# A change to a kernel

A Trainium2 kernel in raw Bass. Each change is traced through the code before it is run; then its result is given, and at the end why.

## The inputs

From the reference program:

~~~python
D_MODEL = 1024
BATCH = 1
SEQ = 256
DEPTH = 2
MOBA_HEADS = 8
HEAD_DIM = D_MODEL // MOBA_HEADS
ROT_DIM = HEAD_DIM // 4
ROPE_THETA = 500000.0
MOBA_BLOCK = 256
MOBA_TOPK = 3
MOBA_Q_CHUNK = 32
DSA_HEADS = 8
DSA_KV_HEADS = 2
DSA_TOPK_MAX = 256
DSA_Q_CHUNK = 128
IDX_HEADS = 8
IDX_DIM = 64
IDX_ROT_DIM = IDX_DIM // 4
D_FF = -(-8 * D_MODEL // (3 * 256)) * 256
MOBA_W = MOBA_HEADS * HEAD_DIM
DSA_QW = DSA_HEADS * HEAD_DIM
DSA_KVW = DSA_KV_HEADS * HEAD_DIM
IDX_QW = IDX_HEADS * IDX_DIM
IN_SIZES = (MOBA_W, MOBA_W, MOBA_W, DSA_QW, DSA_KVW, DSA_KVW, IDX_QW, IDX_DIM, IDX_HEADS, D_MODEL, D_MODEL)
N_IN = 3 * MOBA_W + DSA_QW + 2 * DSA_KVW + IDX_QW + IDX_DIM + IDX_HEADS + 2 * D_MODEL
N_MOD = 6
NORM_EPS = 1e-6
NEG_INF = -1e30
kernel_name = "hybrid_moba_dsa_gated_block"
_drawn_inputs = setup_inputs
def setup_inputs(seed: int = 0) -> dict:
    key = jax.random.key(seed)
    ks = jax.random.split(key, 16)
    f32 = jnp.float32
    x = jax.random.normal(ks[0], (BATCH, SEQ, D_MODEL), f32)
    c = jax.random.normal(ks[1], (BATCH, D_MODEL), f32)
    offset = jax.random.randint(ks[2], (BATCH, 1), 0, 4096, dtype=jnp.int32)
    positions = (offset + jnp.arange(SEQ, dtype=jnp.int32)[None, :]).astype(jnp.int32)
    def nrm(k, shape, fan_in):
        return jax.random.normal(k, shape, f32) * (fan_in ** -0.5)
    def gain(k):
        return 1.0 + 0.05 * jax.random.normal(k, (DEPTH, D_MODEL), f32)
    return {
        "x": x,
        "c": c,
        "positions": positions,
        "w_ada": nrm(ks[3], (DEPTH, D_MODEL, N_MOD * D_MODEL), D_MODEL),
        "b_ada": 0.01 * jax.random.normal(ks[4], (DEPTH, N_MOD * D_MODEL), f32),
        "g_pre_mix": gain(ks[5]),
        "g_post_mix": gain(ks[6]),
        "w_in": nrm(ks[7], (DEPTH, D_MODEL, N_IN), D_MODEL),
        "w_out": nrm(ks[8], (DEPTH, D_MODEL, D_MODEL), D_MODEL),
        "g_pre_ffn": gain(ks[9]),
        "g_post_ffn": gain(ks[10]),
        "w_gate": nrm(ks[11], (DEPTH, D_MODEL, D_FF), D_MODEL),
        "w_up": nrm(ks[12], (DEPTH, D_MODEL, D_FF), D_MODEL),
        "w_down": nrm(ks[13], (DEPTH, D_FF, D_MODEL), D_FF),
    }
def setup_inputs(seed=0):
    import zlib
    import numpy as np
    out = dict(_drawn_inputs(seed))
    spreads = {}
    factors = {}
    for name, (base, spread) in spreads.items():
        noise = np.random.default_rng([zlib.crc32(name.encode()), seed]).standard_normal(out[name].shape)
        drawn = base * np.exp(spread * noise) if base else spread * noise
        out[name] = __import__('jax').numpy.asarray(drawn.astype(out[name].dtype))
    for name, factor in factors.items():
        out[name] = (out[name] * factor).astype(out[name].dtype)
    return out
~~~

## The kernel

This version passes the check below. Parts that the changes do not touch are left out, as marked.

~~~python
from contextlib import ExitStack
import numpy as np
import concourse.bass as bass
from concourse import mybir
P = 128
D = 1024
SEQ = 256
DEPTH = 2
TT = SEQ // P
KT = D // P
DH = 128
HALF = DH // 4 // 2
IH, IDH = 8, 64
IHALF = IDH // 4 // 2
FF = 2816
N_TOP = SEQ // 4
THETA = 500000.0
EPS = 1e-6
NEG = -1e30
TAKEN = -3e38
SCALE = DH ** -0.5
KV_HEADS = 2
UNIT = 2048
SMALL = IDH + IH
HALF_QI = IH * IDH // 2
FIRST_COLS = (SMALL + HALF_QI, HALF_QI)
N_CHUNK = 15
FIRST_HEAD = 3
HEAD_CHUNKS = ([(False, h) for h in range(4)] + [(True, 0), (False, 4), (True, 2), (False, 5)]
               + [(True, 4), (False, 6), (True, 6), (False, 7)])
N_FF = FF // 256
OUT_UNIT = 1 + 2 * (N_CHUNK - 1)
FFN_UNIT = OUT_UNIT + KT // 2
UNITS = FFN_UNIT + 3 * N_FF
RAW, RING = 3, 5
PIECE = 1024
PARTS = 6
ADA_RING = 2
PAIRS = KT // 2
FIRST_ORDER = (("scale", 0), ("unit", 0), ("small", 0), ("shift", 0), ("shift", 1), ("unit", 1),
# ... lines 41 to 43 left out
N_CONST = P + 3 * P + HALF
# ... lines 45 to 47 left out
ALU = mybir.AluOpType
ACT = mybir.ActivationFunctionType
SH1, SC1, GT1, SH2, SC2, GT2 = range(6)
def up_unit(j):
    return FFN_UNIT + (3 * j - 1 if j else 0)
def down_unit(j):
    return FFN_UNIT + (3 * j + 4 if j < N_FF - 1 else 3 * j + 2)
def chunk_units(l, c):
    if c > 1:
        return [2 * c - 1, 2 * c]
    return ([0, 2], [1])[c] if l == 0 else ([0, 1], [2])[c]
def unit_cols(l, u):
    return KT // 2 * FIRST_COLS[0] if u in chunk_units(l, 0) else UNIT
def two_pi_parts():
    rest, parts = 2 * np.pi, []
    for low in (9, 21, 33, 45):
        part = np.floor(rest * 2.0 ** low) / 2.0 ** low
        parts.append(float(part))
        rest -= part
    return parts
RSQRT_BITS = float(0x5F3759DF - 2 ** 22 - 2 ** 31)
NEWTON = 3
ROOT_K = 0.375 ** 0.5
ROUND = 1.5 * 2.0 ** 23
PI_IN = 3.1415925
SPLITS = {2: [u + RING for u in (0, 1, 2)], 3: [u + RING for u in (3, 4)]} \
    | {s: [u + RING for u in chunk_units(0, s - 1)] for s in range(4, N_CHUNK + 1)} \
    | {N_CHUNK + 1: [OUT_UNIT + RING]}
MADE = [p for l in range(DEPTH) for p in (
    (l, GT1), (l, SC2), (l, SH2), (l, GT2), (l + 1, SC1), (l + 1, SH1))][:PARTS * DEPTH - 2]
MIX_PIECES = {1: (2, 0)} | {s: (1, 1) for s in (2, 3, 4)} | {s: (1, 0) for s in (5, 6, 7)} \
    | {s: (1, 1) for s in range(8, 14)} | {14: (1, 0)}
FIRST_PIECES = MIX_PIECES | {1: (0, 0), 9: (2, 1), 13: (2, 1)}
MIX_TABLES = ((8, 12), (5, 11))
def mix_pieces(l, s):
    return (MIX_PIECES if l else FIRST_PIECES).get(s, (0, 0))
TOP_STEPS = range(5, 5 + N_TOP // 16)
def ffn_pieces(l):
    if l + 1 < DEPTH:
        return (0, 2, 3, 3, 3, 3, 3, 3, 2, 2, 0), (4, 8)
    return (1, 1, 1, 1, 1, 1, 1, 1, 0, 0, 0), (9,)
def up_splits(j):
    ahead = [OUT_UNIT + i + RING for i in (1, 2, 3)] if j == 0 else [down_unit(j - 2) + RING] if j > 1 else []
    return ahead, [up_unit(j) + RING, up_unit(j) + 1 + RING]
FIRST_FILL = (4, 5, 8)
FFN_FILL, TURN_FILL = 7, 1
NORMS = [(-1, False, "x", t) for t in range(TT)] + [n for l in range(DEPTH) for n in (
    (l, mid, of, t) for mid in (True, False) for t in range(TT) for of in ("yx" if mid or l + 1 < DEPTH else "y"))]
def squares(n, half=1):
    return n + 1 if n < TT else TT + 2 * (n - TT) + half + 1
def last_norm(n):
    return max((m for m in range(n) if NORMS[m][3] == NORMS[n][3]), default=None)
ATTENDED = [(dsa, h + b) for dsa, h in HEAD_CHUNKS for b in range(1 + dsa)]
HEADS = len(ATTENDED)
def hybrid_decoder_trunk(nc, x_in, c_in, pos_in, const_in, c_row, cols_in, scale_first, shift_first, w_ada, b_ada, gains, w_stream, out):
    with ExitStack() as ctx:
        def sb(name, shape, dt=F32):
            return ctx.enter_context(nc.sbuf_tensor(name, shape, dt))
        def sem(name):
            return ctx.enter_context(nc.semaphore(name))
        ps = ctx.enter_context(nc.psum_tensor("ps", [P, 8, 512], F32))
        QKT, SCO, PTB, OUT = 4, 5, 6, 7
        sb("to_whole_kilobytes", [P, 96])
        minus = sb("minus", [P, P], F32R)
        raw = sb("raw", [P, RAW, UNIT])
        w_hi = sb("w_hi", [P, RING, UNIT], F32R)
# ... lines 114 to 116 left out
        t_hi = sb("t_hi", [P, KT, SEQ], F32R)
# ... lines 118 to 122 left out
        scale_t, shift_t, gate_t, acc = (wide_t[:, i, :] for i in range(4))
        tables = (gate_t, scale_t, shift_t)
        pj = sb("pj", [P, 3, TT, 512])
        hbuf = pj[:, :, :, :].rearrange("p b t n -> p b (t n)")
# ... lines 127 to 153 left out
        cols = sb("cols", [P, 3, KT])
# ... lines 155 to 169 left out
        root = sb("root", [P, TT])
# ... lines 171 to 199 left out
        s_root = sem("root_taken")
# ... lines 201 to 212 left out
        s_act_hi = sem("act_hi_split")
        s_sq = sem("squares_summed")
# ... lines 215 to 227 left out
        s_dve = sem("dve_chain")
# ... lines 229 to 238 left out
        s_y = sem("sublayer_out")
# ... lines 240 to 254 left out
        N_MM, N_ROPE, N_QT, N_TURN, N_SPLIT = 2 * N_CHUNK, N_CHUNK, N_CHUNK - 2, 12 + 2 * N_FF, 12 + 2 * N_FF
# ... lines 256 to 259 left out
        def piece_at(n):
            return ada[:, n % ADA_RING, :], s_ada[n % ADA_RING], 16 * (n // ADA_RING + 1)
        def mm_no(c, t):
            return 2 * t + c + 1 if c < 2 else 2 * c + t + 1
        def turn_no(kind, i):
            return {"h1": -4, "mix": 0, "h2": 4, "m": 8}[kind] + i + 1
        def chunk_bank(l, c, t):
            return SCO if (l, c, t) == (0, 2, 0) else (c % 2) + 2 * t
        def mix_at(m, t, i):
            if i < 2:
                return m[:, i, :, :].rearrange("p k (t n) -> p (k t) n", t=TT)
            return t[:, 4 * (i - 2):4 * (i - 2) + 4, P:2 * P]
        def is_head(c):
            return FIRST_HEAD <= c < N_CHUNK
        def is_pair(c):
            return is_head(c) and HEAD_CHUNKS[c - FIRST_HEAD][0]
        def vhead(c, b=0):
            dsa, h = HEAD_CHUNKS[c - FIRST_HEAD]
            return ATTENDED.index((dsa, h + b))
        def last_head(c):
            return vhead(c, 1 if is_pair(c) else 0)
# ... lines 281 to 283 left out
        N_USED = len(used_units[0])
        def y_no(l, mid, t, half=1):
            return 2 * (4 * l + (0 if mid else 2) + t) + half + 1
        def xup_no(l, mid, t, half=1):
            return 2 * (4 * l + (0 if mid else 2) + t) + half + 1
        def wait_rstd(eng, n):
            eng.wait_ge(s_rstd, n + 1)
        def wait_multiplied(eng, U):
            l, u = U // UNITS, U % UNITS
            if u in used_units[l]:
                eng.wait_ge(s_used, l * N_USED + used_units[l].index(u) + 1)
            elif u < OUT_UNIT:
                c = [chunk_units(l, c)[-1] for c in range(N_CHUNK)].index(u)
                eng.wait_ge(s_mm, l * N_MM + mm_no(c, 1))
            elif u == FFN_UNIT - 1:
                eng.wait_ge(s_y, y_no(l, True, 1))
            elif u == UNITS - 1:
                eng.wait_ge(s_y, y_no(l, False, 1))
            else:
                j = [up_unit(j) + 1 for j in range(N_FF)].index(u)
# ... lines 304 to 306 left out
        def _(sp):
            pieces = [0]
            def load_unit(l, u):
                U = l * UNITS + u
                if U >= DEPTH * UNITS:
                    return
                if U >= RAW:
                    sp.wait_ge(s_lo, U - RAW + 1)
                n = unit_cols(U // UNITS, U % UNITS)
                sp.dma_start(raw[:, U % RAW, 0:n], w_stream[U // UNITS, U % UNITS, :, 0:n]).then_inc(s_raw[U % RAW], 16)
            def load_pieces(count):
                for _ in range(count):
                    n = pieces[0]
                    l, part = MADE[n // KT]
                    dst, landed, _ = piece_at(n)
                    if n >= ADA_RING:
                        sp.wait_ge(s_adause, n - ADA_RING + 1)
                    k = n % KT
                    sp.dma_start(dst, w_ada[l, k * P:(k + 1) * P, part * D:(part + 1) * D]).then_inc(landed, 16)
                    pieces[0] += 1
# ... lines 327 to 375 left out
        def _(pool):
            links = [0]
            def link(ins):
                ins.then_inc(s_pool, 1)
                links[0] += 1
                pool.wait_ge(s_pool, links[0])
            zeroed = [0]
            def seed(buf, l, part, landed):
                nc.gpsimd.memset(buf[:, :], 0.0).then_inc(s_zero, 1)
                zeroed[0] += 1
                pool.wait_ge(s_zero, zeroed[0])
                pool.dma_start(buf[0:1, :], b_ada[l:l + 1, part * D:(part + 1) * D]).then_inc(landed, 16)
            def reduce(n, i):
                pool.wait_ge(s_adause, KT * (n + 1))
                for half in range(2):
                    cols = slice(512 * half, 512 * half + 512)
                    nc.gpsimd.partition_all_reduce(acc[:, cols], tables[i][:, cols], P,
                                                   bass.bass_isa.ReduceOp.add).then_inc(s_reduced, 1)
                    pool.wait_ge(s_reduced, 2 * n + half + 1)
            def finish(n, i, l, which):
                reduce(n, i)
                pool.dma_start(tables[i][:, :], gains[which, l:l + 1, :].broadcast_to([P, D])).then_inc(s_gain, 16)
            def finish_shift(n, done):
                reduce(n, 2)
                nc.gpsimd.tensor_copy(shift_t[:, :], acc[:, :]).then_inc(s_shift, 1)
                pool.wait_ge(s_shift, done)
# ... lines 402 to 464 left out
        def _(act):
            def split_hi(l, u, part=None):
                U = l * UNITS + u
# ... lines 468 to 478 left out
            def copy_chunk(l, c, t):
                act.wait_ge(s_mm, l * N_MM + mm_no(c, t))
                src = ps[:, chunk_bank(l, c, t), :]
                if c < 2 and l:
                    act.wait_ge(s_turn, l * N_TURN + turn_no("h1", 3))
                if c == 0:
                    nc.scalar.activation(kiw[:, t, :], src[:, 0:SMALL], ACT.Copy)
# ... lines 486 to 508 left out
            def softmax_exp(l, v):
                n = l * HEADS + v
                act.wait_ge(s_ttr, n + 1)
                if n:
                    act.wait_ge(s_prT, n)
                if n > 1:
                    act.wait_ge(s_gated, n - 1)
                nc.scalar.activation(prob[:, 0:P], sx[:, 0:P], ACT.Exp, bias=nmax[:, v % 2, 0:1], scale=-1.0,
                                     accum_out=rsum[:, v % 2, 0:1])
                nc.scalar.activation(prob[:, P:3 * P], sx[:, P:3 * P], ACT.Exp, bias=nmax[:, v % 2, 1:2], scale=-1.0,
                                     accum_out=rsum[:, v % 2, 1:2]).then_inc(s_exp, 1)
            def copy_probT(l, v):
                act.wait_ge(s_prT, l * HEADS + v + 1)
                if v:
                    act.wait_ge(s_av, l * HEADS + v)
                else:
                    act.wait_ge(s_iacc, 4 * l + 4)
                nc.scalar.activation(probT, ps[:, PTB, 0:3 * P], ACT.Copy).then_inc(s_pT, 1)
            def copy_qkT(l, c):
                act.wait_ge(s_qT, l * N_QT + c - 1)
                if c == 2:
                    nc.scalar.activation(kbT[:, :], ps[:, QKT, :], ACT.Copy).then_inc(s_qkT, 1)
                    return
                if c > FIRST_HEAD:
                    act.wait_ge(s_sco, l * HEADS + last_head(c - 1) + 1)
                nc.scalar.activation(qkT[:, :], ps[:, QKT, :], ACT.Copy).then_inc(s_qkT, 1)
            def copy_index(l):
                act.wait_ge(s_iT, l * 3 + 1)
                nc.scalar.activation(kiT[:, :], ps[:, OUT, 0:SEQ], ACT.Copy).then_inc(s_iqk, 1)
                for i, bank in enumerate((QKT, PTB)):
                    act.wait_ge(s_iT, l * 3 + 2 + i)
                    nc.scalar.activation(region[:, 512 * i:512 * i + 512], ps[:, bank, :], ACT.Copy).then_inc(s_iqk, 1)
            def rectify(l, i):
                act.wait_ge(s_logit, 4 * l + i + 1)
                if i:
                    act.wait_ge(s_iacc, 4 * l + i)
                for b, bank in enumerate((SCO, OUT)):
                    ins = nc.scalar.activation(relu[:, b, :], ps[:, bank, 0:3 * P], ACT.Relu, scale=float(IDH) ** -0.5)
                ins.then_inc(s_relu, 1)
            def act_hi(l, kind, i, dst, src):
                act.wait_ge(s_turn, l * N_TURN + turn_no(kind, i))
                nc.scalar.activation(dst, src, ACT.Copy).then_inc(s_act_hi, 1)
            def h_hi(l, kind, t):
                for i in range(2):
                    act_hi(l, kind, 2 * t + i, t_hi[:, 4 * i:4 * i + 4, t * P:(t + 1) * P],
                           ps[:, PTB + i, :].rearrange("p (k n) -> p k n", k=4))
            def h_rest(l, kind):
                for i in range(2):
                    act.wait_ge(s_taken, 4 * l + (2 if kind == "h2" else 0) + i - 1)
                    nc.scalar.activation(t_lo[:, 4 * i:4 * i + 4, 0:P], ps[:, PTB + i, :].rearrange("p (k n) -> p k n", k=4),
                                         ACT.Copy).then_inc(s_act_lo, 1)
            def mix_hi(l, i):
                act_hi(l, "mix", i, mix_at(m_hi, t_hi, i), ps[:, QKT, :].rearrange("p (k n) -> p k n", k=4))
            def m_hi_split(l, j, t):
                if j > 1:
                    wait_multiplied(act, l * UNITS + down_unit(j - 2))
                act_hi(l, "m", 2 * j + t, m_hi[:, j % 2, :, t * P:(t + 1) * P],
                       ps[:, PTB + t, 0:256].rearrange("p (k n) -> p k n", k=2))
            def sum_squares(n):
                l, mid, of, t = NORMS[n]
                if l < 0:
                    act.wait_ge(s_x, 16)
                if n > 1:
                    wait_rstd(act, last_norm(n))
                if n:
                    act.wait_ge(s_sq, squares(n - 1))
                if l < 0:
                    nc.scalar.activation(ps[:, 0:2, :].rearrange("p b n -> p (b n)"), x[:, t, :], ACT.Square,
                                         scale=(2.0 * D) ** -0.5, accum_out=ssq[:, t, 0:1]).then_inc(s_sq, 1)
                    return
                for half in range(2):
                    cols = slice(512 * half, 512 * half + 512)
                    if of == "y":
                        act.wait_ge(s_y, y_no(l, mid, t, half))
                    else:
                        act.wait_ge(s_xup, xup_no(l, mid, t, half))
                    nc.scalar.activation(junk[:, cols], ps[:, 2 * t + half, :] if of == "y" else x[:, t, cols], ACT.Square,
                                         scale=float(D) ** -0.5, accum_out=ssq[:, t, half:half + 1]).then_inc(s_sq, 1)
                act.wait_ge(s_sq, squares(n))
                act.wait_ge(s_base, n - TT + 1)
                nc.scalar.activation(root[:, t:t + 1], ssq[:, t, 1:2], ACT.Sqrt, bias=base[:, t:t + 1]).then_inc(s_root, 1)
            def call_root(count):
                if count == 0:
                    act.wait_ge(s_ones, 1)
                else:
                    act.wait_ge(s_called, count)
                nc.scalar.activation(called[:, :], ones[:, 0:1], ACT.Sqrt).then_inc(s_called, 1)
            def border(l, mid):
                to, kind = (l, "h2") if mid else (l + 1, "h1")
                own = [n for n, norm in enumerate(NORMS) if norm[:2] == (l, mid)]
                for n in own:
                    if l >= 0 and NORMS[n][2:] == ("x", 1):
                        h_hi(to, kind, 0)
                        h_rest(to, kind)
                    sum_squares(n)
                if l >= 0 and to < DEPTH:
                    h_hi(to, kind, 1)
            def first_hi(k):
                act.wait_ge(s_first_cols, k + 1)
                if k > 1:
                    act.wait_ge(s_first_lo, k - 1)
                nc.scalar.activation(ffn_m[:, k % 2, :], ps[:, QKT + k % 4, 0:SEQ], ACT.Identity,
                                     bias=first_shift[:, 1, k:k + 1], scale=first_scale[:, k:k + 1]).then_inc(s_first_h, 1)
                act.wait_ge(s_first_h, k + 1)
                nc.scalar.activation(t_hi[:, k, :], ffn_m[:, k % 2, :], ACT.Copy).then_inc(s_first_hi, 1)
            def copy_rows(p):
                act.wait_ge(s_rows, p + 1)
                nc.scalar.activation(scale_rows[p % 2], ps[:, QKT + 2 * p % 4, 2 * P:4 * P], ACT.Copy).then_inc(s_rows_sb, 1)
# ... lines 617 to 622 left out
            wait_rstd(act, 0)
            nc.scalar.activation(hbuf[:, 0, :], x[:, 0, :], ACT.Copy, scale=rstd[:, 0:1]).then_inc(s_xn, 1)
            copy_rows(0)
            act.wait_ge(s_c_wide, 1)
            nc.scalar.activation(c_rows, ps[:, PTB:PTB + 2, :].rearrange("p b n -> p (b n)"), ACT.Silu).then_inc(s_c_rows, 1)
            split_hi(0, 0)
            first_hi(0)
# ... lines 630 to 644 left out
            act.wait_ge(s_ident, 16)
            nc.scalar.activation(minus[:, :], ident, ACT.Copy, scale=-1.0).then_inc(s_minus, 1)
            for l in range(DEPTH):
                copy_chunk(l, 0, 0)
# ... lines 649 to 732 left out
        def _(dve):
            links = [0]
            def link(ins):
                ins.then_inc(s_dve, 1)
                links[0] += 1
                dve.wait_ge(s_dve, links[0])
            def split_lo(l, u, part=None, made=None):
                U = l * UNITS + u
# ... lines 741 to 744 left out
                if part:
                    a = n // 2
                    dve.wait_ge(part, u - RAW + 1)
                    nc.vector.tensor_tensor(w_lo[:, U % RING, 0:a], raw[:, U % RAW, 0:a],
                                            w_hi[:, U % RING, 0:a].bitcast(F32), ALU.subtract).then_inc(made, 1)
                dve.wait_ge(s_hi, U + 1)
                nc.vector.tensor_tensor(w_lo[:, U % RING, a:n], raw[:, U % RAW, a:n],
                                        w_hi[:, U % RING, a:n].bitcast(F32), ALU.subtract).then_inc(s_lo, 1)
            def split_lo_half(l, u, half):
                U = l * UNITS + u
                cols = slice(half * UNIT // 2, (half + 1) * UNIT // 2)
                dve.wait_ge(s_hi, U + 1)
                ins = nc.vector.tensor_tensor(w_lo[:, U % RING, cols], raw[:, U % RAW, cols],
                                              w_hi[:, U % RING, cols].bitcast(F32), ALU.subtract)
                if half:
                    ins.then_inc(s_lo, 1)
# ... lines 761 to 775 left out
            def first_rms():
                tiles = [(rms[:, t, 0:1], rstd[:, t:t + 1], rms[:, t, 1:2], ssq[:, t, 0:1]) for t in range(TT)]
                done = [0, 0]
                def linked(t, ins):
                    ins.then_inc(s_dve, 1)
                    links[0] += 1
                    done[t] = links[0]
                for t, (u, y, e, sq) in enumerate(tiles):
                    linked(t, nc.vector.tensor_scalar(u, sq, EPS / 2, None, ALU.add))
                for t, (u, y, e, sq) in enumerate(tiles):
                    dve.wait_ge(s_dve, done[t])
                    linked(t, nc.vector.tensor_scalar(y.bitcast(I32), u.bitcast(I32), -0.5, RSQRT_BITS, ALU.mult, ALU.add))
                for step in range(NEWTON):
                    for t, (u, y, e, sq) in enumerate(tiles):
                        dve.wait_ge(s_dve, done[t])
                        linked(t, nc.vector.scalar_tensor_tensor(out=e, in0=y, scalar=u, in1=y, op0=ALU.mult, op1=ALU.mult))
                    for t, (u, y, e, sq) in enumerate(tiles):
                        dve.wait_ge(s_dve, done[t])
                        ins = nc.vector.scalar_tensor_tensor(out=y, in0=e, scalar=1.5, in1=y, op0=ALU.subtract, op1=ALU.mult)
                        if step < NEWTON - 1:
# ... lines 796 to 798 left out
            def first_sums(k):
                dve.wait_ge(s_shift_in[k % 4], 16 * (k // 4 + 1))
                if k:
                    dve.wait_ge(s_first_sh, k)
                nc.vector.tensor_tensor_reduce(junk, shift_at[k % 4], c_rows, 1.0, 0.0, ALU.mult, ALU.add,
                                               first_shift[:, 0, k:k + 1]).then_inc(s_first_sh, 1)
            def first_columns(k):
                dve.wait_ge(s_mod, k + 1)
                nc.vector.tensor_scalar(first_scale[:, k:k + 1], ps[:, QKT + k % 4, SEQ:SEQ + 1], cols[:, 1, k:k + 1],
                                        cols[:, 0, k:k + 1], ALU.add, ALU.mult)
                dve.wait_ge(s_first_sh, k + 1)
                nc.vector.tensor_tensor(first_shift[:, 1, k:k + 1], first_shift[:, 0, k:k + 1], cols[:, 2, k:k + 1],
                                        ALU.add).then_inc(s_first_cols, 1)
            def first_lo(k):
                dve.wait_ge(s_first_hi, k + 1)
                nc.vector.tensor_tensor(t_lo[:, k, :], ffn_m[:, k % 2, :], t_hi[:, k, :].bitcast(F32),
                                        ALU.subtract).then_inc(s_first_lo, 1)
            def make_table(n):
                table, extra = ((gate_t, 0.0), (scale_t, 1.0))[(n - 1) % 2]
                dve.wait_ge(s_gain, 16 * n)
                nc.vector.scalar_tensor_tensor(out=table[:, :], in0=acc[:, :], scalar=extra, in1=table[:, :],
                                               op0=ALU.add, op1=ALU.mult).then_inc(s_table, 1)
# ... lines 821 to 863 left out
            def mask_scores(l, v):
                n = l * HEADS + v
                dve.wait_ge(s_sco, n + 1)
                if n:
                    dve.wait_ge(s_exp, n)
                m = keep if ATTENDED[v][0] else causal
                for t, cols in enumerate((slice(0, P), slice(P, 3 * P))):
                    ins = nc.vector.tensor_tensor_reduce(sx[:, cols], ps[:, SCO, cols], m[:, cols], -SCALE, 3e38,
                                                         ALU.add, ALU.min, nmax[:, v % 2, t:t + 1])
                ins.then_inc(s_ttr, 1)
# ... lines 874 to 907 left out
            def take_top(last):
                for t, cols in enumerate((slice(0, P), slice(P, 3 * P))):
                    ins = nc.vector.max(max8[:, t, :], score[:, cols])
                link(ins)
                for t, cols in enumerate((slice(0, P), slice(P, 3 * P))):
                    ins = nc.vector.match_replace(score[:, cols], max8[:, t, :], score[:, cols], TAKEN)
                link(ins)
                if last:
                    link(nc.vector.tensor_scalar(keep[:, :], score[:, :], 0.5 * TAKEN, NEG, ALU.is_gt, ALU.mult))
                    link(nc.vector.tensor_tensor(keep[:, :], keep[:, :], causal, ALU.add))
            def act_lo(l, kind, i, dst, src, hi):
                dve.wait_ge(s_act_hi, l * N_SPLIT + turn_no(kind, i))
                nc.vector.tensor_tensor(dst, src, hi.bitcast(F32), ALU.subtract).then_inc(s_act_lo, 1)
            def h_lo(l, kind):
                t = 1
                for i in range(2):
                    at = (slice(None), slice(4 * i, 4 * i + 4), slice(t * P, (t + 1) * P))
                    act_lo(l, kind, 2 * t + i, t_lo[at], ps[:, PTB + i, :].rearrange("p (k n) -> p k n", k=4), t_hi[at])
            def mix_lo(l, i):
                act_lo(l, "mix", i, mix_at(m_lo, t_lo, i), ps[:, QKT, :].rearrange("p (k n) -> p k n", k=4),
                       mix_at(m_hi, t_hi, i))
            def m_lo_split(l, j, t):
                at = (slice(None), j % 2, slice(None), slice(t * P, (t + 1) * P))
                act_lo(l, "m", 2 * j + t, m_lo[at], ps[:, PTB + t, 0:256].rearrange("p (k n) -> p k n", k=2), m_hi[at])
            def scaled(l, mid, t):
                dve.wait_ge(s_xup, xup_no(l, mid, t))
                for half in range(2):
                    cols = slice(512 * half, 512 * half + 512)
                    nc.vector.tensor_tensor(hbuf[:, t, cols], x[:, t, cols], scale_t[:, cols], ALU.mult).then_inc(s_dve, 1)
                    links[0] += 1
                    if half == 0:
                        first_half(NORMS.index((l, mid, "x", t)))
                made[t] = links[0]
            def normed(l, mid, t):
                inverse_root(NORMS.index((l, mid, "x", t)))
                wait_rstd(dve, NORMS.index((l, mid, "x", t)))
                dve.wait_ge(s_dve, made[t])
                for i in range(2):
                    cols = slice(512 * i, 512 * i + 512)
                    shift = shift_t[:, cols]
                    nc.vector.scalar_tensor_tensor(out=hbuf[:, t, cols], in0=hbuf[:, t, cols],
                                                   scalar=rstd[:, t:t + 1], in1=shift,
                                                   op0=ALU.mult, op1=ALU.add).then_inc(s_h, 1)
                    if i == 0 and t == 0:
                        first_half(NORMS.index((l, mid, "y", 1)))
            def first_half(n):
                t = NORMS[n][3]
                dve.wait_ge(s_sq, squares(n, 0))
                nc.vector.tensor_scalar(base[:, t:t + 1], ssq[:, t, 0:1], EPS, None, ALU.add).then_inc(s_base, 1)
            def negated_squares(n):
                t = NORMS[n][3]
                dve.wait_ge(s_sq, squares(n))
                dve.wait_ge(s_base, n - TT + 1)
                nc.vector.tensor_scalar(rms[:, t, 0:1], ssq[:, t, 1:2], base[:, t:t + 1], -ROOT_K, ALU.add,
                                        ALU.mult).then_inc(s_dve, 1)
                links[0] += 1
            def inverse_root(n):
                t = NORMS[n][3]
                negated_squares(n)
                dve.wait_ge(s_root, n - TT + 1)
                nc.vector.reciprocal(rstd[:, t:t + 1], root[:, t:t + 1]).then_inc(s_dve, 1)
                links[0] += 1
                dve.wait_ge(s_dve, links[0])
                corrected(t)
            def corrected(t):
                u, e, y = rms[:, t, 0:1], rms[:, t, 1:2], rstd[:, t:t + 1]
                link(nc.vector.scalar_tensor_tensor(out=e, in0=y, scalar=u, in1=y, op0=ALU.mult, op1=ALU.mult))
                link(nc.vector.scalar_tensor_tensor(out=e, in0=e, scalar=1.25 / ROOT_K, in1=e, op0=ALU.add, op1=ALU.mult))
                nc.vector.scalar_tensor_tensor(out=y, in0=e, scalar=1.875, in1=y, op0=ALU.add, op1=ALU.mult).then_inc(s_rstd, 1)
            def gated(l, mid, t):
                n = NORMS.index((l, mid, "y", t))
                if t == 0 or l + 1 == DEPTH and not mid:
                    first_half(n)
                y = rstd[:, t:t + 1]
                ready = t == 1 and (mid or l + 1 < DEPTH)
                if ready:
                    negated_squares(n)
                    summed = links[0]
                for half in range(2):
                    cols = slice(512 * half, 512 * half + 512)
                    dve.wait_ge(s_sq, squares(n, half))
                    nc.vector.tensor_tensor(hbuf[:, t, cols], ps[:, 2 * t + half, :], gate_t[:, cols],
                                            ALU.mult).then_inc(s_dve, 1)
                    links[0] += 1
                    if half == 0:
                        if not ready:
                            negated_squares(n)
                            summed = links[0]
                        else:
                            dve.wait_ge(s_root, n - TT + 1)
                            nc.vector.reciprocal(y, root[:, t:t + 1]).then_inc(s_dve, 1)
                            links[0] += 1
                            summed = links[0]
                made[t] = links[0]
                if not ready:
                    dve.wait_ge(s_root, n - TT + 1)
                    nc.vector.reciprocal(y, root[:, t:t + 1]).then_inc(s_dve, 1)
                    links[0] += 1
                    summed = links[0]
                dve.wait_ge(s_dve, summed)
                corrected(t)
            def added(l, mid, t):
                wait_rstd(dve, NORMS.index((l, mid, "y", t)))
                dve.wait_ge(s_dve, made[t])
                if not mid and l + 1 == DEPTH:
                    for i in range(2):
                        cols = slice(512 * i, 512 * i + 512)
                        nc.vector.scalar_tensor_tensor(out=x[:, t, cols], in0=hbuf[:, t, cols], scalar=rstd[:, t:t + 1],
                                                       in1=x[:, t, cols], op0=ALU.mult, op1=ALU.add).then_inc(s_final, 1)
                    return
                for i in range(2):
                    cols = slice(512 * i, 512 * i + 512)
                    nc.vector.scalar_tensor_tensor(out=x[:, t, cols], in0=hbuf[:, t, cols], scalar=rstd[:, t:t + 1],
                                                   in1=x[:, t, cols], op0=ALU.mult, op1=ALU.add).then_inc(s_xup, 1)
            made = [0, 0]
            def border(l, mid):
                to, kind = (l, "h2") if mid else (l + 1, "h1")
# ... lines 1025 to 1045 left out
            nc.vector.tensor_tensor_reduce(junk, x[:, 1, :], x[:, 1, :], 0.5 / D, 0.0, ALU.mult, ALU.add,
                                           ssq[:, 1, 0:1]).then_inc(s_sq, 1)
            dve.wait_ge(s_sq, TT)
            first_rms()
            wait_rstd(dve, 1)
            nc.vector.tensor_scalar(hbuf[:, 1, :], x[:, 1, :], rstd[:, 1:2], None, ALU.mult).then_inc(s_xn, 1)
            dve.wait_ge(s_cols, 16)
            link(nc.vector.tensor_scalar(cols[:, 1, :], cols[:, 1, :], 1.0, None, ALU.add))
# ... lines 1054 to 1084 left out
            for l in range(DEPTH):
# ... lines 1086 to 1135 left out
                for j in range(N_FF):
# ... lines 1137 to 1143 left out
                    for t in range(TT):
# ... lines 1145 to 1150 left out
                        if j:
                            dve.wait_ge(s_turn, l * N_TURN + turn_no("m", 2 * (j - 1) + t))
                        nc.vector.tensor_tensor(ffn_m[:, t, :], ffn_s[:, t, :], ps[:, QKT + t, 256:512],
                                                ALU.mult).then_inc(s_m, 1)
# ... lines 1155 to 1168 left out
                border(l, False)
        @block.tensor
        def _(pe):
            def product(dst, hi, lo, w_h, w_l, first, last):
                nc.tensor.matmul(dst, hi, w_h, start=first, stop=False)
                nc.tensor.matmul(dst, hi, w_l, start=False, stop=False)
                return nc.tensor.matmul(dst, lo, w_h, start=False, stop=last)
            def hi_then_lo(l, kind, t, dst, cols, unit):
                for part in ("hi", "lo"):
                    for k in range(KT):
                        U, a = l * UNITS + unit(k), (k % 4) * cols
                        if k % 4 == 0:
                            if part == "hi":
                                pe.wait_ge(s_act_hi, l * N_SPLIT + turn_no(kind, 2 * t + k // 4))
                                if t == 0:
                                    pe.wait_ge(s_lo, U + 1)
                            else:
                                pe.wait_ge(s_act_lo, l * N_SPLIT + turn_no(kind, 2 * t + k // 4))
                        w_h, w_l = w_hi[:, U % RING, a:a + cols], w_lo[:, U % RING, a:a + cols]
                        if part == "hi":
                            if t == 0 and k in (0, 4):
                                pe.wait_ge(s_minus, 1)
                                nc.tensor.matmul(ps[:, PTB + k // 4, :], minus[:, :], t_hi[:, k:k + 4, 0:P],
                                                 start=False, stop=True, skip_group_check=True).then_inc(s_taken, 1)
                            nc.tensor.matmul(dst, t_hi[:, k, t * P:(t + 1) * P], w_h, start=k == 0, stop=False)
                            nc.tensor.matmul(dst, t_hi[:, k, t * P:(t + 1) * P], w_l, start=False, stop=False)
                        else:
                            ins = nc.tensor.matmul(dst, t_lo[:, k, t * P:(t + 1) * P], w_h, start=False, stop=k == KT - 1)
                            if t == 1 and k == 3:
                                ins.then_inc(s_used, 1)
                return ins
            def project(l, c, t, between=None):
                units = chunk_units(l, c)
                cols = FIRST_COLS[c] if c < 2 else 512
                bank = chunk_bank(l, c, t)
# ... lines 1204 to 1213 left out
                for k in range(KT):
                    U = l * UNITS + units[k // per]
# ... lines 1216 to 1225 left out
            def down(l, u, t, hi, lo, first, last, between=None):
                U = l * UNITS + u
                pe.wait_ge(s_lo, U + 1)
                for n in range(2):
# ... lines 1230 to 1234 left out
                    if last:
                        ins.then_inc(s_y, 1)
                    if between and n == 0:
                        between()
                if not last and t == 1:
                    ins.then_inc(s_used, 1)
            def turn(dst, blocks, signal):
                for i, blk in enumerate(blocks):
                    ins = nc.tensor.transpose(dst[:, i * P:(i + 1) * P], blk, ident)
                ins.then_inc(signal, 1)
            def turn_h(l, kind, t):
                for i in range(2):
                    pe.wait_ge(s_h, 8 * l - (4 if kind == "h1" else 0) + 2 * t + i + 1)
                    if t:
                        pe.wait_ge(s_act_lo, l * N_SPLIT + turn_no(kind, i))
                    for k in range(4):
                        ins = nc.tensor.matmul(ps[:, PTB + i, k * P:(k + 1) * P], hbuf[:, t, (4 * i + k) * P:(4 * i + k + 1) * P],
                                               ident, start=k == 0, stop=k == 3, is_transpose=True)
                    ins.then_inc(s_turn, 1)
            def turn_index(l):
                pe.wait_ge(s_roped, l * N_ROPE + 2)
                turn(ps[:, OUT, :], [kid[:, t, :, :].rearrange("p a n -> p (a n)") for t in range(TT)], s_iT)
                for i, bank in enumerate((QKT, PTB)):
                    turn(ps[:, bank, :], [pj[:, 1, t, (2 * i + j) * P:(2 * i + j + 1) * P]
                                          for j in range(2) for t in range(TT)], s_iT)
            def turn_qk(l, c):
                pe.wait_ge(s_roped, l * N_ROPE + c + 1)
                if c == 2:
                    pe.wait_ge(s_iqk, 3 * l + 2)
                else:
                    pe.wait_ge(s_qkT, l * N_QT + c - 2)
                step = 2 if is_pair(c) else 1
                turn(ps[:, QKT, :], [pj[:, c % 3, t, step * j * P:(step * j + 1) * P]
                                     for j in range(2) for t in range(TT)], s_qT)
# ... lines 1269 to 1281 left out
            def scores(l, c, b):
# ... lines 1283 to 1293 left out
                nc.tensor.matmul(ps[:, SCO, 0:P], q[:, 0:P], k[:, 0:P], start=True, stop=True)
                nc.tensor.matmul(ps[:, SCO, P:3 * P], q[:, P:SEQ], k, start=True, stop=True).then_inc(s_sco, 1)
            def turn_prob(l, v):
                n = l * HEADS + v
                pe.wait_ge(s_exp, n + 1)
                if v:
                    pe.wait_ge(s_pT, n)
                else:
                    pe.wait_ge(s_iqk, 3 * l + 3)
                turn(ps[:, PTB, :], [prob[:, i * P:(i + 1) * P] for i in range(3)], s_prT)
# ... lines 1304 to 1316 left out
            def fill(bank, stationary, moving, cols, count, at=0):
                for _ in range(count):
                    nc.tensor.matmul(ps[:, bank, at:at + cols], stationary, moving, start=True, stop=True)
            def keep_on(bank, count):
                fill(bank, ones[:, :], ones[:, :], P, count, 2 * P)
            def partial_rows(p):
                bank = QKT + 2 * p % 4
                pe.wait_ge(s_scale_in[p % 2], 16 * (p // 2 + 1))
                if p > 1:
                    pe.wait_ge(s_first_h, 2 * p - 3)
                for k in range(KT):
                    j = 32 * (k % 4)
                    ins = nc.tensor.matmul(ps[j:j + 32, bank, 2 * P:4 * P], cs_wide[:, k, :],
                                           scale_at[p % 2][:, k * 2 * P:(k + 1) * 2 * P], start=k < 4, stop=k > 3)
                ins.then_inc(s_rows, 1)
            def scale_columns(p):
                pe.wait_ge(s_rows_sb, p + 1)
                for i in range(2):
                    if p > 1:
                        pe.wait_ge(s_first_h, 2 * p + i - 3)
                    k = 2 * p + i
                    nc.tensor.matmul(ps[:, QKT + k % 4, 2 * P:3 * P], scale_rows[p % 2][:, i * P:(i + 1) * P],
                                     pick[:, :].broadcast_to([P, P]), start=True, stop=True)
                    turn(ps[:, QKT + k % 4, :], [hbuf[:, t, k * P:(k + 1) * P] for t in range(TT)], s_mod)
# ... lines 1341 to 1354 left out
            def first_products(k, chunks):
                for t in range(TT):
                    for c in chunks:
                        first_product(c, t, k)
# ... lines 1359 to 1410 left out
            def turn_mixed(l, i):
                pe.wait_ge(s_gated, l * HEADS + 1 + max(v for v, (_, h) in enumerate(ATTENDED) if h // 2 == i))
                if i < 2:
                    pe.wait_ge(s_qkT, l * N_QT + N_QT - 1 + i)
                if i:
                    pe.wait_ge(s_act_lo, l * N_SPLIT + turn_no("mix", i - 1))
                turn(ps[:, QKT, :],
                     [mixed[:, t, (2 * i + k) * P:(2 * i + k + 1) * P] for k in range(2) for t in range(TT)], s_turn)
            def out_unit(l, i, t, between=None):
                pe.wait_ge(s_act_lo, l * N_SPLIT + turn_no("mix", i))
                if i == 0:
                    pe.wait_ge(s_pj, l * N_MM + mm_no(N_CHUNK - 1, t))
                down(l, OUT_UNIT + i, t, mix_at(m_hi, t_hi, i), mix_at(m_lo, t_lo, i), i == 0, i == KT // 2 - 1, between)
            def up(l, j, t, between=None):
# ... lines 1425 to 1431 left out
                for k in range(KT):
                    U = l * UNITS + up_unit(j) + k // 4
# ... lines 1434 to 1441 left out
            def turn_m(l, j, t):
                pe.wait_ge(s_m, 2 * (l * N_FF + j) + t + 1)
                pe.wait_ge(s_act_lo, l * N_SPLIT + (turn_no("m", 2 * (j - 1) + t) if j else turn_no("h2", 2 + t)))
                turn(ps[:, PTB + t, :], [ffn_m[:, t, k * P:(k + 1) * P] for k in range(2)], s_turn)
            def down_chunk(l, j, t):
                pe.wait_ge(s_act_lo, l * N_SPLIT + turn_no("m", 2 * j + t))
                if j == 0:
                    pe.wait_ge(s_xup, xup_no(l, True, t))
                down(l, down_unit(j), t, mix_at(m_hi, t_hi, j % 2), mix_at(m_lo, t_lo, j % 2), j == 0, j == N_FF - 1)
# ... lines 1451 to 1531 left out
_INS = ("x_in", "c_in", "pos_in", "const_in", "c_row", "cols_in", "scale_first", "shift_first", "w_ada", "b_ada", "gains", "w_stream")
# ... lines 1533 to 1545 left out
        def put(u, rows):
            k = rows.shape[0] // P
            flat = rows.reshape(k, P, -1).transpose(1, 0, 2).reshape(P, -1)
            stream[l, u, :, :flat.shape[1]] = flat
# ... lines 1550 to 1585 left out
def kernel(**inputs):
    import concourse.bacc as bacc
    from concourse.bass_utils import run_bass_kernel_spmd
    nc = bacc.Bacc("TRN2", target_bir_lowering=False, num_devices=1)
    arrays = {k: np.ascontiguousarray(v) for k, v in laid_out(**inputs).items()}
    args = [nc.dram_tensor(n, arrays[n].shape, mybir.dt.from_np(arrays[n].dtype), kind="ExternalInput").ap() for n in _INS]
    out = nc.dram_tensor("out", (TT, P, D), F32, kind="ExternalOutput").ap()
    hybrid_decoder_trunk(nc, *args, out)
    r = run_bass_kernel_spmd(nc, [arrays], core_ids=[0])
    return r.results[0]["out"].reshape(1, SEQ, D)
~~~

## The check

Each version is built for the chip and then run in the instruction-level simulator with its race detector on. The run must end, and the outputs must be finite and agree with the reference within bounds. A version can fail by a data race, a semaphore race, a deadlock, NaN or inf, wrong values, a read of memory that it has not written, or a refusal by the build. The simulator fills memory that was never written with NaN and refuses most reads of bytes that still belong to an earlier tile.

## Change 1, to the kernel above

~~~diff
--- before.py
+++ after.py
@@ -90,7 +90,7 @@
     ahead = [OUT_UNIT + i + RING for i in (1, 2, 3)] if j == 0 else [down_unit(j - 2) + RING] if j > 1 else []
     return ahead, [up_unit(j) + RING, up_unit(j) + 1 + RING]
 FIRST_FILL = (4, 5, 8)
-FFN_FILL, TURN_FILL = 7, 1
+FFN_FILL, TURN_FILL = 5, 1
 NORMS = [(-1, False, "x", t) for t in range(TT)] + [n for l in range(DEPTH) for n in (
     (l, mid, of, t) for mid in (True, False) for t in range(TT) for of in ("yx" if mid or l + 1 < DEPTH else "y"))]
 def squares(n, half=1):
@@ -548,8 +548,8 @@
             def act_hi(l, kind, i, dst, src):
                 act.wait_ge(s_turn, l * N_TURN + turn_no(kind, i))
                 nc.scalar.activation(dst, src, ACT.Copy).then_inc(s_act_hi, 1)
-            def h_hi(l, kind, t):
-                for i in range(2):
+            def h_hi(l, kind, t, halves=(0, 1)):
+                for i in halves:
                     act_hi(l, kind, 2 * t + i, t_hi[:, 4 * i:4 * i + 4, t * P:(t + 1) * P],
                            ps[:, PTB + i, :].rearrange("p (k n) -> p k n", k=4))
             def h_rest(l, kind):
@@ -584,9 +584,14 @@
                         act.wait_ge(s_xup, xup_no(l, mid, t, half))
                     nc.scalar.activation(junk[:, cols], ps[:, 2 * t + half, :] if of == "y" else x[:, t, cols], ACT.Square,
                                          scale=float(D) ** -0.5, accum_out=ssq[:, t, half:half + 1]).then_inc(s_sq, 1)
+                turned = mid and of == "y" and t == 1
+                if turned:
+                    h_hi(l, "h2", 0, (0,))
                 act.wait_ge(s_sq, squares(n))
                 act.wait_ge(s_base, n - TT + 1)
                 nc.scalar.activation(root[:, t:t + 1], ssq[:, t, 1:2], ACT.Sqrt, bias=base[:, t:t + 1]).then_inc(s_root, 1)
+                if turned:
+                    h_hi(l, "h2", 0, (1,))
             def call_root(count):
                 if count == 0:
                     act.wait_ge(s_ones, 1)
@@ -598,7 +603,8 @@
                 own = [n for n, norm in enumerate(NORMS) if norm[:2] == (l, mid)]
                 for n in own:
                     if l >= 0 and NORMS[n][2:] == ("x", 1):
-                        h_hi(to, kind, 0)
+                        if not mid:
+                            h_hi(to, kind, 0)
                         h_rest(to, kind)
                     sum_squares(n)
                 if l >= 0 and to < DEPTH:
@@ -948,8 +954,8 @@
                     nc.vector.scalar_tensor_tensor(out=hbuf[:, t, cols], in0=hbuf[:, t, cols],
                                                    scalar=rstd[:, t:t + 1], in1=shift,
                                                    op0=ALU.mult, op1=ALU.add).then_inc(s_h, 1)
-                    if i == 0 and t == 0:
-                        first_half(NORMS.index((l, mid, "y", 1)))
+                if t == 0:
+                    first_half(NORMS.index((l, mid, "y", 1)))
             def first_half(n):
                 t = NORMS[n][3]
                 dve.wait_ge(s_sq, squares(n, 0))
@@ -974,32 +980,33 @@
                 link(nc.vector.scalar_tensor_tensor(out=e, in0=y, scalar=u, in1=y, op0=ALU.mult, op1=ALU.mult))
                 link(nc.vector.scalar_tensor_tensor(out=e, in0=e, scalar=1.25 / ROOT_K, in1=e, op0=ALU.add, op1=ALU.mult))
                 nc.vector.scalar_tensor_tensor(out=y, in0=e, scalar=1.875, in1=y, op0=ALU.add, op1=ALU.mult).then_inc(s_rstd, 1)
+            def gate_half(l, t, half):
+                cols = slice(512 * half, 512 * half + 512)
+                nc.vector.tensor_tensor(hbuf[:, t, cols], ps[:, 2 * t + half, :], gate_t[:, cols],
+                                        ALU.mult).then_inc(s_dve, 1)
+                links[0] += 1
+                made[t] = links[0]
             def gated(l, mid, t):
                 n = NORMS.index((l, mid, "y", t))
                 if t == 0 or l + 1 == DEPTH and not mid:
                     first_half(n)
                 y = rstd[:, t:t + 1]
-                ready = t == 1 and (mid or l + 1 < DEPTH)
-                if ready:
+                if t == 1 and not mid and l + 1 < DEPTH:
                     negated_squares(n)
+                    dve.wait_ge(s_sq, squares(n, 0))
+                    gate_half(l, t, 0)
+                    dve.wait_ge(s_root, n - TT + 1)
+                    nc.vector.reciprocal(y, root[:, t:t + 1]).then_inc(s_dve, 1)
+                    links[0] += 1
                     summed = links[0]
-                for half in range(2):
-                    cols = slice(512 * half, 512 * half + 512)
-                    dve.wait_ge(s_sq, squares(n, half))
-                    nc.vector.tensor_tensor(hbuf[:, t, cols], ps[:, 2 * t + half, :], gate_t[:, cols],
-                                            ALU.mult).then_inc(s_dve, 1)
-                    links[0] += 1
-                    if half == 0:
-                        if not ready:
-                            negated_squares(n)
-                            summed = links[0]
-                        else:
-                            dve.wait_ge(s_root, n - TT + 1)
-                            nc.vector.reciprocal(y, root[:, t:t + 1]).then_inc(s_dve, 1)
-                            links[0] += 1
-                            summed = links[0]
-                made[t] = links[0]
-                if not ready:
+                    dve.wait_ge(s_y, y_no(l, mid, t, 1))
+                    gate_half(l, t, 1)
+                else:
+                    dve.wait_ge(s_sq, squares(n, 0))
+                    gate_half(l, t, 0)
+                    dve.wait_ge(s_y, y_no(l, mid, t, 1))
+                    gate_half(l, t, 1)
+                    negated_squares(n)
                     dve.wait_ge(s_root, n - TT + 1)
                     nc.vector.reciprocal(y, root[:, t:t + 1]).then_inc(s_dve, 1)
                     links[0] += 1
@@ -1186,9 +1193,11 @@
                                 pe.wait_ge(s_act_lo, l * N_SPLIT + turn_no(kind, 2 * t + k // 4))
                         w_h, w_l = w_hi[:, U % RING, a:a + cols], w_lo[:, U % RING, a:a + cols]
                         if part == "hi":
-                            if t == 0 and k in (0, 4):
+                            if t == 0 and k < 2:
                                 pe.wait_ge(s_minus, 1)
-                                nc.tensor.matmul(ps[:, PTB + k // 4, :], minus[:, :], t_hi[:, k:k + 4, 0:P],
+                                if k:
+                                    pe.wait_ge(s_act_hi, l * N_SPLIT + turn_no(kind, 1))
+                                nc.tensor.matmul(ps[:, PTB + k, :], minus[:, :], t_hi[:, 4 * k:4 * k + 4, 0:P],
                                                  start=False, stop=True, skip_group_check=True).then_inc(s_taken, 1)
                             nc.tensor.matmul(dst, t_hi[:, k, t * P:(t + 1) * P], w_h, start=k == 0, stop=False)
                             nc.tensor.matmul(dst, t_hi[:, k, t * P:(t + 1) * P], w_l, start=False, stop=False)
~~~

### Trace

1. The hunks, in order.
- `FFN_FILL` 7 to 5: a count of filler matmuls on TensorE; its use is left out.
- `h_hi` gains `halves`: selects which of banks `PTB + i` (6, 7) is copied to `t_hi`; `s_turn`, `s_act_hi`.
- `sum_squares`: for `mid`, "y", `t == 1`, `h_hi(l, "h2", 0, (0,))` goes before the Sqrt and `(1,)` after it; `s_turn`, `s_act_hi`, `s_base`, `s_root`.
- ScalarE `border`: `h_hi(to, kind, 0)` is dropped for `mid`.
- `normed`: `first_half` of norm ("y", 1) moves behind the second half; `s_h`, `s_sq`, `s_base`.
- `gate_half` and `gated`: the gate products are reordered; banks 0 to 3, `hbuf`, `s_sq`, `s_y`, `s_root`, `s_dve`, `made`.
- `hi_then_lo`: the `minus` matmuls move from k = 0, 4 to k = 0, 1; banks 6, 7, `s_act_hi`, `s_taken`.

2. Numbers. `NORMS`: n = 0, 1 are the first norms; layer 0 mid is n = 2 (y,0), 3 (x,0), 4 (y,1), 5 (x,1); layer 0 end is n = 6 to 9; layer 1 mid is 10 to 13; layer 1 end is 14 (y,0), 15 (y,1). `squares(n, half) = 2 + 2(n-2) + half + 1`: `squares(2,0)` = 3, `squares(2)` = 4, `squares(4,0)` = 7, `squares(4)` = 8. `y_no(0, True, 0, half)` = 1, 2; for t = 1 it is 3, 4.

3. `FFN_FILL`. `fill` writes with `start=True, stop=True` and has no semaphore. Fewer repeats change time only. The call site is left out.

4. Moved `h_hi` on ScalarE, layer 0, n = 4. The order becomes: Square bank 2, Square bank 3, wait `s_turn >= turn_no("h2",0)` = 5, copy bank 6, wait `s_sq >= 8`, wait `s_base >= 3`, Sqrt, wait `s_turn >= 6`, copy bank 7. Does this close a cycle? `turn_h(0,"h2",0)` needs `s_h >= 1` and `>= 2`, both from `normed(0, True, 0)`, which needs `s_root >= 2` from n = 3, issued earlier on ScalarE. `s_base` = 3 comes from `first_half(4)`, now after both `s_h` increments; it waits `s_sq >= 7`, given by the first Square of n = 4, ahead of the new waits. On TensorE, `turn_h` must be reached without root 4: of TensorE's signals the squares of n = 4 need `s_y >= 4` only. The main order of TensorE and the body of VectorE's `border` are left out. The printed lines show no cycle.

5. `s_act_hi` order. The copies still count h2 index 0, then 1, then (end of `border`) 2, 3, so values 5, 6, 7, 8 keep their meaning. `h_rest` then waits `s_taken >= 4*0 + 2 + i - 1` = 1, 2 at layer 0. The number of `s_taken` increments per `hi_then_lo` stays two, bank 6 first, bank 7 second. Counts agree.

6. `normed`. `first_half(4)` writes `base[:, 1]` and reads `ssq[:, 1, 0:1]` after `s_sq >= 7`. It is one instruction later on the same queue, and ScalarE's `act.wait_ge(s_base, n - TT + 1)` still guards the read. The `s_base` order (n = 3 in `scaled`, then n = 4) is kept.

7. `hi_then_lo`, t = 0. At k = 0 the wait `s_act_hi >= turn_no(kind, 0)` precedes the write to bank 6 with `t_hi[:, 0:4, 0:P]`. At k = 1 the new `pe.wait_ge(s_act_hi, ... turn_no(kind, 1))` precedes the write to bank 7 with `t_hi[:, 4:8, 0:P]`; that value means ScalarE's read of bank 7 and its write of `t_hi` are complete. The accumulation with `start=False` rests on the written bits set by `turn_h`; between them lie matmuls to `dst` with `start=k == 0`, a different bank by `chunk_bank` (0 to 3, or 5). The Trainium skill, "PSUM — Partial Sum Buffer", states that a first matmul clears bits only in its own bank. This move is closed by the added wait.

8. `gated`, first branch (`t == 1`, not mid, l = 0, n = 8). `negated_squares(8)` comes first and waits `s_sq >= squares(8)` = 16, so both Squares (banks 2 and 3) are complete before either `gate_half`. The reciprocal follows `s_root >= 7`; `dve.wait_ge(s_dve, summed)` covers `rms` and `rstd` for `corrected`. `added` waits `made[1]`, set by the last `gate_half`. Safe.

9. `gated`, else branch, first trip: l = 0, mid, t = 0, n = 2. Removed: `dve.wait_ge(s_sq, squares(n, half))` for half 1, and the `negated_squares(n)` that stood between the halves with its wait `s_sq >= 4`. VectorE now runs: `first_half(2)` after `s_sq >= 3`; `gate_half(0, 0, 0)` reading bank 0 after `s_sq >= 3`; `dve.wait_ge(s_y, y_no(l, mid, t, 1))`, value 2; `gate_half(0, 0, 1)` reading `ps[:, 1, :]`. ScalarE in `sum_squares(2)`, half 1: `act.wait_ge(s_y, y_no(l, mid, t, half))`, value 2, then Square reading `ps[:, 2 * t + half, :]`, also bank 1, which raises `s_sq` to 4. Is anything ordering the two reads of bank 1? VectorE has seen only `s_sq >= 3` at that point; `s_sq >= 4` arrives in `negated_squares`, after the read. ScalarE's Square waits on nothing that VectorE signals after its read. Both are released by the same `s_y` value. The TensorE write is ordered before both, so the data is present, but the two readers are unordered over all 128 partitions of one bank.

10. Does read against read count? The Trainium skill, "PSUM — Partial Sum Buffer", states that two different engines on one bank and quadrant at once raise a collision error, a ScalarE read with a VectorE read included, and that colliding readers mostly get wrong data. The earlier wait on `squares(n, half)` and the one in `negated_squares(n)`, which stood ahead of the second product, kept VectorE off the bank until ScalarE finished. In time the overlap is likely: ScalarE starts the Square of bank 1 as `s_sq` reaches 3, VectorE does a one-column `first_half` and one 512-column product, then starts on bank 1 near the end of ScalarE's 512-column pass. Whatever the timing, no semaphore orders them. This is a bank conflict.

11. Later trips of the else branch. n = 4 (mid, t = 1): banks 2, 3. Whether waits in the left-out `border` give `s_sq >= 8` earlier cannot be seen; the printed `first_half(4)` gives only 7, so bank 3 is exposed likewise. n = 6 (t = 0): wait `s_y >= 6`, bank 1, `s_sq` seen 11 of 12, exposed. Last trip n = 15: `s_y >= 16`, bank 3, `s_sq` seen 29 of 30, exposed. For n = 2 an earlier wait for 4 has no printed source, since `gated` is what first waits on those squares.

12. Remaining parts of the else branch. `negated_squares` waits `s_sq` and `s_base`, the reciprocal waits `s_root`, and `summed` is the last link, so `corrected` reads finished `rms` and `rstd`. The values computed are unchanged. Operands keep one PSUM input each; no space grows.

13. Weighing. The moved `h_hi`, `first_half` and `minus` matmuls close on printed waits, with a deadlock possible only through unseen orders. The unordered ScalarE and VectorE reads of bank 1 at n = 2 exist on every schedule and are met at the first mid-layer border, just before the moved `h_hi` is reached. The doubt is whether the detector counts two reads. The forecast is a PSUM bank conflict reported as a data race.

Verdict before the run: it fails with a data race (chance of passing: 25 in 100).

### Result

The version failed with a data race.

~~~text
PsumBankConflict: PSUM bank conflict (core 0): Activation READ(ps) and the earlier DVE READ(ps) both use PSUM bank 1, partitions 0-31, and nothing orders them: the earlier instruction is DVE instruction #446 and engine Activation is only synchronized with DVE instructions through #442.
Prior Instruction I-2915 : DVE TensorTensor wait:S[sublayer_out]>=2 out=[dt.float32@pj_set+512:[[3072, 128], [1, 512]]] in=[dt.float32@ps_set+512:[[4096, 128], [1, 512]], dt.float32@wide_t_set+2560:[[4096, 128], [1, 512]]] op=AluOpType.mult  update:S[dve_chain]++1
Current Instruction I-1154 : ACT Activation wait:S[sublayer_out]>=2 out=[dt.float32@pj_set+2560:[[3072, 128], [1, 512]], dt.float32@ssq_set+1:[[4, 128], [1, 1]]] in=[dt.float32@ps_set+512:[[4096, 128], [1, 512]], 0, 0.03125, 0] func=ActivationFunctionType.Square  update:S[squares_summed]++1
~~~

## Trying a fix

Step 9 found it: bank 1 of `ps`, read by DVE #446 and by ScalarE's Square, both behind `sublayer_out` >= 2. The repair must put `gate_half(l, t, 1)` behind `squares(n, 1)`, which also covers step 11's trips; the first branch already waits in `negated_squares`.

~~~diff
--- before.py
+++ after.py
@@ -1005,5 +1005,5 @@
                     dve.wait_ge(s_sq, squares(n, 0))
                     gate_half(l, t, 0)
-                    dve.wait_ge(s_y, y_no(l, mid, t, 1))
+                    dve.wait_ge(s_sq, squares(n, 1))
                     gate_half(l, t, 1)
                     negated_squares(n)
~~~

Each Square signals `s_sq` only after its bank read, and it waited `s_y` first, so the new wait orders both the TensorE write and the ScalarE read before VectorE's product. No count changes. Both Squares stand before the moved `h_hi`, so the wait closes no cycle there. A second fault could still hide in the moved copies or the moved `minus` matmuls, whose callers are partly left out; their printed waits look complete. Chance of passing: 85 in 100.

The patched version passed the check.

The run confirms that the new wait orders the two reads, and that a count of 5 for `FFN_FILL` and the moved copies and `minus` matmuls pass together with it; no hunk was tested alone, and the patched version was not run on a chip. The patch cures the fault. It gives up only the overlap of the second product with the second Square. No other printed place needs mending.

## Why change 1 failed

The rule that decides the case is in the Trainium skill, "PSUM — Partial Sum Buffer": two engines on one bank and quadrant at once collide, reads against reads included. In the original kernel `dve.wait_ge(s_sq, squares(n, half))`, and for the second product also the wait in `negated_squares(n)` ahead of it, kept each product behind the Square of the same bank. On a chip, wherever the reads overlap, the same page reports status 1004 and mostly wrong data.

The trace in hindsight. Step 9 decided it, and step 10 supplied the rule. The result settles the doubt in step 13: the detector counts two reads. Steps 3, 4, 7 and 11 touched left-out lines (the `fill` call site, TensorE's main order, the callers of `hi_then_lo`, VectorE's `border`). Step 7 took the bank of `dst` from `chunk_bank`, which the printed lines do not show for kind "h2". Step 10's timing was an estimate that the message does not bear out: the step put VectorE's read near the end of ScalarE's pass, and the message names the VectorE read as the earlier one. The patched version keeps `FFN_FILL` at 5 and the moved `h_hi`, `first_half` and `minus` matmuls, and it ran to the end, so step 3 held in that run and step 4's possible deadlock did not occur in the simulator. The later exposures of step 11 are not reported in the message; the patched wait covers them too.

To carry over. When a wait before a PSUM read is changed from another reader's completion semaphore to the producer's semaphore, check whether the other reader is a different engine on the same bank and quadrant, and whether anything else orders the two reads. Two engines that read one bank and quadrant need an order between themselves; reads of different banks, or of different quadrants of one bank, do not.
